# SSD decay exponentials: order of the off-diagonal blocks on the Activation engine and their waits on the Vector engine's minimum

A Trainium2 kernel in raw Bass, reviewed for correctness before it was run.

## The reference

~~~python
import jax, jax.numpy as jnp
from jax import lax
import numpy as np
D_MODEL = 1024
BATCH = 1
SEQ = 256
DEPTH = 2
DEC_BATCH = 1
DEC_SEQ = 256
PAST_LEN = 128
N_EVEN = (DEPTH + 1) // 2
N_ODD = DEPTH // 2
EPS = 1e-6
SSD_HEADS = 16
SSD_HEAD_DIM = 64
SSD_INNER = SSD_HEADS * SSD_HEAD_DIM
SSD_GROUPS = 2
SSD_HPG = SSD_HEADS // SSD_GROUPS
SSD_STATE = 128
SSD_CONV = 3
SSD_CHUNK = 128
SSD_CONV_DIM = SSD_INNER + 2 * SSD_GROUPS * SSD_STATE
MLA_HEADS = 8
MLA_Q_LORA = 256
MLA_KV_LORA = 128
MLA_NOPE = 128
MLA_ROPE = 64
MLA_V = 128
MLA_QBLOCK = 128
ROPE_THETA = 10000.0
EVEN_IN = SSD_INNER + SSD_CONV_DIM + 2 * SSD_HEADS + MLA_Q_LORA + MLA_KV_LORA + MLA_ROPE
EVEN_MIX = SSD_INNER + MLA_HEADS * MLA_V
GLA_HEADS = 4
GLA_KEY = D_MODEL // 2
GLA_VAL = D_MODEL
GLA_HK = GLA_KEY // GLA_HEADS
GLA_HV = GLA_VAL // GLA_HEADS
GLA_GATE_RANK = 16
GLA_GATE_NORM = 16.0
GLA_CHUNK = 64
ODD_IN = 2 * GLA_KEY + 2 * GLA_VAL + 2 * GLA_GATE_RANK
D_FF = 2816
FFN_CONV = 3
kernel_name = 'hybrid_ssd_mla_gla_encoder'
def rmsnorm(x, w):
    xf = x.astype(jnp.float32)
    y = xf * lax.rsqrt(jnp.mean(xf * xf, axis=-1, keepdims=True) + EPS)
    return (y * w.astype(jnp.float32)).astype(x.dtype)
def dwconv_centred(x, w, b):
    k, c = w.shape
    y = lax.conv_general_dilated(x, w[:, None, :].astype(x.dtype), window_strides=(1,),
                                 padding=[(k // 2, k // 2)],
                                 dimension_numbers=('NWC', 'WIO', 'NWC'),
                                 feature_group_count=c)
    return y + b.astype(x.dtype)
def to_chunks(t, size):
    b, s = t.shape[:2]
    return jnp.moveaxis(t.reshape((b, s // size, size) + t.shape[2:]), 1, 0)
def from_chunks(t):
    t = jnp.moveaxis(t, 0, 1)
    return t.reshape((t.shape[0], t.shape[1] * t.shape[2]) + t.shape[3:])
def flip_seq(t):
    return jnp.flip(t, axis=1)
def ssd_scan(x, dt, a, b_in, c_in):
    bsz, _, g, e, p = x.shape
    n = b_in.shape[-1]
    causal = jnp.tril(jnp.ones((SSD_CHUNK, SSD_CHUNK), dtype=bool))[None, :, :, None, None]
    def step(state, inp):
        xc, dtc, bc, cc = inp
        acum = jnp.cumsum(dtc * a, axis=1)
        diff = acum[:, :, None] - acum[:, None, :]
        decay = jnp.exp(jnp.where(causal, diff, -jnp.inf))
        cb = jnp.einsum('blgn,bsgn->blsg', cc, bc)
        scores = cb[..., None] * decay * dtc[:, None]
        y = jnp.einsum('blsge,bsgep->blgep', scores, xc)
        y = y + jnp.einsum('blgn,bgepn->blgep', cc, state) * jnp.exp(acum)[..., None]
        w_end = jnp.exp(acum[:, -1:] - acum) * dtc
        state = state * jnp.exp(acum[:, -1])[..., None, None] + jnp.einsum('bsge,bsgep,bsgn->bgepn', w_end, xc, bc)
        return state, y
    state0 = jnp.zeros((bsz, g, e, p, n), jnp.float32)
    _, ys = lax.scan(step, state0, (to_chunks(x, SSD_CHUNK), to_chunks(dt, SSD_CHUNK),
                                    to_chunks(b_in, SSD_CHUNK), to_chunks(c_in, SSD_CHUNK)))
    return from_chunks(ys)
def rope_tables(s):
    inv = 1.0 / (ROPE_THETA ** (jnp.arange(0, MLA_ROPE, 2, dtype=jnp.float32) / MLA_ROPE))
    ang = jnp.arange(s, dtype=jnp.float32)[:, None] * inv[None, :]
    return jnp.cos(ang), jnp.sin(ang)
def apply_rope(t, cos, sin):
    t1, t2 = jnp.split(t.astype(jnp.float32), 2, axis=-1)
    return jnp.concatenate([t1 * cos - t2 * sin, t1 * sin + t2 * cos], axis=-1).astype(t.dtype)
def mla_attention(q_a, kv_a, q_norm_w, w_qb, kv_norm_w, w_kvb):
    bsz, s, _ = q_a.shape
    q = jnp.einsum('bsr,rf->bsf', rmsnorm(q_a, q_norm_w), w_qb).reshape(bsz, s, MLA_HEADS, MLA_NOPE + MLA_ROPE)
    q_nope, q_rope = q[..., :MLA_NOPE], q[..., MLA_NOPE:]
    c_kv = rmsnorm(kv_a[..., :MLA_KV_LORA], kv_norm_w)
    k_rope = kv_a[..., MLA_KV_LORA:]
    cos, sin = rope_tables(s)
    q_rope = apply_rope(q_rope, cos[None, :, None], sin[None, :, None])
    k_rope = apply_rope(k_rope, cos[None], sin[None])
    w_kvb = w_kvb.reshape(MLA_KV_LORA, MLA_HEADS, MLA_NOPE + MLA_V)
    w_uk, w_uv = w_kvb[..., :MLA_NOPE], w_kvb[..., MLA_NOPE:]
    q_lat = jnp.einsum('bshd,chd->bshc', q_nope, w_uk)
    scale = (MLA_NOPE + MLA_ROPE) ** -0.5
    def block(qs):
        ql, qr = qs
        sc = jnp.einsum('bqhc,bkc->bhqk', ql, c_kv) + jnp.einsum('bqhr,bkr->bhqk', qr, k_rope)
        pr = jax.nn.softmax(sc.astype(jnp.float32) * scale, axis=-1).astype(c_kv.dtype)
        return jnp.einsum('bhqk,bkc->bqhc', pr, c_kv)
    o_lat = from_chunks(lax.map(block, (to_chunks(q_lat, MLA_QBLOCK), to_chunks(q_rope, MLA_QBLOCK))))
    o = jnp.einsum('bshc,chd->bshd', o_lat, w_uv)
    return o.reshape(bsz, s, MLA_HEADS * MLA_V)
def ssd_mla_mixer(h, w_in, conv_w, conv_b, a_log, dt_bias, d_skip, ssd_norm_w,
                  q_norm_w, w_qb, kv_norm_w, w_kvb, w_out):
    bsz, s, _ = h.shape
    f32 = jnp.float32
    proj = jnp.einsum('bsd,df->bsf', h, w_in)
    o1 = SSD_INNER
    o2 = o1 + SSD_CONV_DIM
    o3 = o2 + 2 * SSD_HEADS
    o4 = o3 + MLA_Q_LORA
    z, xbc, dt_raw, q_a, kv_a = jnp.split(proj, [o1, o2, o3, o4], axis=-1)
    xbc = jax.nn.silu(dwconv_centred(xbc, conv_w, conv_b))
    xs, b_in, c_in = jnp.split(xbc, [SSD_INNER, SSD_INNER + SSD_GROUPS * SSD_STATE], axis=-1)
    xs = xs.reshape(bsz, s, SSD_GROUPS, SSD_HPG, SSD_HEAD_DIM).astype(f32)
    b_in = b_in.reshape(bsz, s, SSD_GROUPS, SSD_STATE).astype(f32)
    c_in = c_in.reshape(bsz, s, SSD_GROUPS, SSD_STATE).astype(f32)
    dt = jax.nn.softplus(dt_raw.astype(f32).reshape(bsz, s, 2, SSD_GROUPS, SSD_HPG)
                         + dt_bias.astype(f32).reshape(2, SSD_GROUPS, SSD_HPG))
    a = -jnp.exp(a_log.astype(f32)).reshape(2, SSD_GROUPS, SSD_HPG)
    y_fwd = ssd_scan(xs, dt[:, :, 0], a[0], b_in, c_in)
    y_bwd = flip_seq(ssd_scan(flip_seq(xs), flip_seq(dt[:, :, 1]), a[1], flip_seq(b_in), flip_seq(c_in)))
    y = y_fwd + y_bwd + xs * d_skip.astype(f32).reshape(SSD_GROUPS, SSD_HPG)[:, :, None]
    gate = jax.nn.silu(z.astype(f32)).reshape(bsz, s, SSD_GROUPS, SSD_INNER // SSD_GROUPS)
    y = y.reshape(bsz, s, SSD_GROUPS, SSD_INNER // SSD_GROUPS) * gate
    y = rmsnorm(y, ssd_norm_w.reshape(SSD_GROUPS, SSD_INNER // SSD_GROUPS)).reshape(bsz, s, SSD_INNER).astype(h.dtype)
    o_mla = mla_attention(q_a, kv_a, q_norm_w, w_qb, kv_norm_w, w_kvb)
    return jnp.einsum('bsf,fd->bsd', jnp.concatenate([y, o_mla], axis=-1), w_out)
def gla_scan(q, k, v, g):
    bsz, _, nh, dk = q.shape
    dv = v.shape[-1]
    causal = jnp.tril(jnp.ones((GLA_CHUNK, GLA_CHUNK), dtype=bool))[None, :, :, None]
    def step(state, inp):
        qc, kc, vc, gc = inp
        gcum = jnp.cumsum(gc, axis=1)
        q_t = qc * jnp.exp(gcum)
        k_t = kc * jnp.exp(-gcum)
        att = jnp.where(causal, jnp.einsum('blhk,bshk->blsh', q_t, k_t), 0.0)
        o = jnp.einsum('blsh,bshv->blhv', att, vc) + jnp.einsum('blhk,bhkv->blhv', q_t, state)
        g_end = gcum[:, -1]
        state = state * jnp.exp(g_end)[..., None] + jnp.einsum('bshk,bshv->bhkv', kc * jnp.exp(g_end[:, None] - gcum), vc)
        return state, o
    state0 = jnp.zeros((bsz, nh, dk, dv), jnp.float32)
    _, os_ = lax.scan(step, state0, (to_chunks(q, GLA_CHUNK), to_chunks(k, GLA_CHUNK),
                                     to_chunks(v, GLA_CHUNK), to_chunks(g, GLA_CHUNK)))
    return from_chunks(os_)
def gla_mixer(h, w_in, w_gk2, b_gk, norm_w, w_out):
    bsz, s, _ = h.shape
    f32 = jnp.float32
    proj = jnp.einsum('bsd,df->bsf', h, w_in)
    q, k, v, g, lr = jnp.split(proj, [GLA_KEY, 2 * GLA_KEY, 2 * GLA_KEY + GLA_VAL, 2 * GLA_KEY + 2 * GLA_VAL], axis=-1)
    lr = lr.reshape(bsz, s, 2, GLA_GATE_RANK).astype(f32)
    gk = jax.nn.log_sigmoid(jnp.einsum('bsdr,drk->bsdk', lr, w_gk2.astype(f32)) + b_gk.astype(f32)) / GLA_GATE_NORM
    gk = gk.reshape(bsz, s, 2, GLA_HEADS, GLA_HK)
    q = q.reshape(bsz, s, GLA_HEADS, GLA_HK).astype(f32) * GLA_HK ** -0.5
    k = k.reshape(bsz, s, GLA_HEADS, GLA_HK).astype(f32)
    v = v.reshape(bsz, s, GLA_HEADS, GLA_HV).astype(f32)
    o = gla_scan(q, k, v, gk[:, :, 0]) + flip_seq(gla_scan(flip_seq(q), flip_seq(k), flip_seq(v), flip_seq(gk[:, :, 1])))
    o = rmsnorm(o, norm_w) * jax.nn.silu(g.reshape(bsz, s, GLA_HEADS, GLA_HV).astype(f32))
    return jnp.einsum('bsf,fd->bsd', o.reshape(bsz, s, GLA_VAL).astype(h.dtype), w_out)
def conv_ffn(h, w_in, conv_w, conv_b, w_out):
    u = dwconv_centred(jnp.einsum('bsd,df->bsf', h, w_in), conv_w, conv_b)
    gate, up = jnp.split(u, 2, axis=-1)
    return jnp.einsum('bsf,fd->bsd', jax.nn.gelu(gate, approximate=True) * up, w_out)
def trunk(x, p):
    for layer in range(DEPTH):
        i = layer // 2
        h = rmsnorm(x, p['norm_w'][layer, 0])
        if layer % 2 == 0:
            m = ssd_mla_mixer(h, p['hyb_w_in'][i], p['ssd_conv_w'][i], p['ssd_conv_b'][i], p['ssd_a_log'][i],
                              p['ssd_dt_bias'][i], p['ssd_d'][i], p['ssd_norm_w'][i], p['mla_q_norm_w'][i],
                              p['mla_w_qb'][i], p['mla_kv_norm_w'][i], p['mla_w_kvb'][i], p['hyb_w_out'][i])
        else:
            m = gla_mixer(h, p['gla_w_in'][i], p['gla_w_gk2'][i], p['gla_b_gk'][i], p['gla_norm_w'][i], p['gla_w_out'][i])
        x = x + rmsnorm(m, p['norm_w'][layer, 1])
        h = rmsnorm(x, p['norm_w'][layer, 2])
        f = conv_ffn(h, p['ffn_w_in'][layer], p['ffn_conv_w'][layer], p['ffn_conv_b'][layer], p['ffn_w_out'][layer])
        x = x + rmsnorm(f, p['norm_w'][layer, 3])
    return x
def setup_inputs(seed: int = 0) -> dict:
    key = jax.random.key(seed)
    ks = iter(jax.random.split(key, 32))
    f32 = jnp.float32
    def w(shape, fan_in):
        return jax.random.normal(next(ks), shape, f32) * fan_in ** -0.5
    def gain(shape):
        return 1.0 + 0.05 * jax.random.normal(next(ks), shape, f32)
    def small(shape):
        return 0.01 * jax.random.normal(next(ks), shape, f32)
    x_prompt = jax.random.normal(next(ks), (BATCH, SEQ, D_MODEL), f32)
    x_sample = jax.random.normal(next(ks), (DEC_BATCH, DEC_SEQ, D_MODEL), f32)
    hyb_w_in = w((N_EVEN, D_MODEL, EVEN_IN), D_MODEL)
    ssd_conv_w = w((N_EVEN, SSD_CONV, SSD_CONV_DIM), SSD_CONV)
    ssd_conv_b = small((N_EVEN, SSD_CONV_DIM))
    ssd_a_log = jnp.log(jax.random.uniform(next(ks), (N_EVEN, 2, SSD_HEADS), f32, 1.0, 16.0))
    dt0 = jnp.exp(jax.random.uniform(next(ks), (N_EVEN, 2, SSD_HEADS), f32, float(np.log(1e-3)), float(np.log(1e-1))))
    ssd_dt_bias = dt0 + jnp.log(-jnp.expm1(-dt0))
    ssd_d = 1.0 + 0.1 * jax.random.normal(next(ks), (N_EVEN, SSD_HEADS), f32)
    ssd_norm_w = gain((N_EVEN, SSD_INNER))
    mla_q_norm_w = gain((N_EVEN, MLA_Q_LORA))
    mla_w_qb = w((N_EVEN, MLA_Q_LORA, MLA_HEADS * (MLA_NOPE + MLA_ROPE)), MLA_Q_LORA)
    mla_kv_norm_w = gain((N_EVEN, MLA_KV_LORA))
    mla_w_kvb = w((N_EVEN, MLA_KV_LORA, MLA_HEADS * (MLA_NOPE + MLA_V)), MLA_KV_LORA)
    hyb_w_out = w((N_EVEN, EVEN_MIX, D_MODEL), EVEN_MIX)
    gla_w_in = w((N_ODD, D_MODEL, ODD_IN), D_MODEL)
    gla_w_gk2 = w((N_ODD, 2, GLA_GATE_RANK, GLA_KEY), GLA_GATE_RANK)
    gla_b_gk = 0.1 * jax.random.normal(next(ks), (N_ODD, 2, GLA_KEY), f32)
    gla_norm_w = gain((N_ODD, GLA_HV))
    gla_w_out = w((N_ODD, GLA_VAL, D_MODEL), GLA_VAL)
    ffn_w_in = w((DEPTH, D_MODEL, 2 * D_FF), D_MODEL)
    ffn_conv_w = w((DEPTH, FFN_CONV, 2 * D_FF), FFN_CONV)
    ffn_conv_b = small((DEPTH, 2 * D_FF))
    ffn_w_out = w((DEPTH, D_FF, D_MODEL), D_FF)
    norm_w = gain((DEPTH, 4, D_MODEL))
    return {'x_prompt': x_prompt, 'x_sample': x_sample,
            'hyb_w_in': hyb_w_in, 'ssd_conv_w': ssd_conv_w, 'ssd_conv_b': ssd_conv_b,
            'ssd_a_log': ssd_a_log, 'ssd_dt_bias': ssd_dt_bias, 'ssd_d': ssd_d, 'ssd_norm_w': ssd_norm_w,
            'mla_q_norm_w': mla_q_norm_w, 'mla_w_qb': mla_w_qb, 'mla_kv_norm_w': mla_kv_norm_w,
            'mla_w_kvb': mla_w_kvb, 'hyb_w_out': hyb_w_out,
            'gla_w_in': gla_w_in, 'gla_w_gk2': gla_w_gk2, 'gla_b_gk': gla_b_gk,
            'gla_norm_w': gla_norm_w, 'gla_w_out': gla_w_out,
            'ffn_w_in': ffn_w_in, 'ffn_conv_w': ffn_conv_w, 'ffn_conv_b': ffn_conv_b, 'ffn_w_out': ffn_w_out,
            'norm_w': norm_w}
def reference(x_prompt, x_sample, hyb_w_in, ssd_conv_w, ssd_conv_b, ssd_a_log, ssd_dt_bias, ssd_d, ssd_norm_w,
              mla_q_norm_w, mla_w_qb, mla_kv_norm_w, mla_w_kvb, hyb_w_out,
              gla_w_in, gla_w_gk2, gla_b_gk, gla_norm_w, gla_w_out,
              ffn_w_in, ffn_conv_w, ffn_conv_b, ffn_w_out, norm_w):
    params = dict(hyb_w_in=hyb_w_in, ssd_conv_w=ssd_conv_w, ssd_conv_b=ssd_conv_b, ssd_a_log=ssd_a_log,
                  ssd_dt_bias=ssd_dt_bias, ssd_d=ssd_d, ssd_norm_w=ssd_norm_w,
                  mla_q_norm_w=mla_q_norm_w, mla_w_qb=mla_w_qb, mla_kv_norm_w=mla_kv_norm_w,
                  mla_w_kvb=mla_w_kvb, hyb_w_out=hyb_w_out,
                  gla_w_in=gla_w_in, gla_w_gk2=gla_w_gk2, gla_b_gk=gla_b_gk, gla_norm_w=gla_norm_w,
                  gla_w_out=gla_w_out, ffn_w_in=ffn_w_in, ffn_conv_w=ffn_conv_w, ffn_conv_b=ffn_conv_b,
                  ffn_w_out=ffn_w_out, norm_w=norm_w)
    y_prompt = trunk(x_prompt, params)
    y_sample = trunk(x_sample, params)
    return (y_prompt, y_sample)
_drawn_inputs = setup_inputs
def setup_inputs(seed=0):
    import zlib
    import numpy as np
    out = dict(_drawn_inputs(seed))
    spreads = {}
    factors = {'ssd_conv_b': 13.257,
     'mla_q_norm_w': 7.316,
     'mla_kv_norm_w': 4.346,
     'ffn_conv_b': 4.053,
     'ssd_d': 4.194,
     'ssd_norm_w': 4.375}
    for name, (base, spread) in spreads.items():
        noise = np.random.default_rng([zlib.crc32(name.encode()), seed]).standard_normal(out[name].shape)
        drawn = base * np.exp(spread * noise) if base else spread * noise
        out[name] = __import__('jax').numpy.asarray(drawn.astype(out[name].dtype))
    for name, factor in factors.items():
        out[name] = (out[name] * factor).astype(out[name].dtype)
    return out
~~~

## The kernel before

This version failed with a data race:

~~~text
PsumBankConflict: PSUM bank conflict (core 0): Activation READ(bank2) and the earlier DVE READ(bank2) both use PSUM bank 2, partitions 0-31, and nothing orders them: the earlier instruction is DVE instruction #107 and engine Activation is only synchronized with DVE instructions through #106. Two engines may not access one 2048-byte PSUM bank within the same 32-partition quadrant at the same time, reads included and whether or not their bytes overlap (here partitions 0-127 on DVE and 0-127 on Activation): the bank is one single-ported RAM per partition and the hardware does not arbitrate. On trn2 the NEFF runs to completion and NRT reports TRAINIUM_NC_ERROR_TYPE_PSUM_COLLISION (NRT_EXEC_COMPLETED_WITH_ERR, code 1004), a colliding read can return corrupted data and a colliding Activation or DVE write is mostly dropped; measured for every pairing of a PE write, an Activation read or write and a DVE read or write in one block, clean across quadrants and across banks. Order the two with a semaphore wait, or put them on different banks. (neuron-cc's scheduler fences such pairs, in a pass concourse does not run; Tile serializes the accesses to each PSUM bank.)
Prior Instruction I-3336 : DVE TensorTensor wait:S[a_mm]>=2 out=[dt.float32@ebuf0_set+128:[[1536, 128], [768, 2], [512, 2], [1, 128]]] in=[dt.float32@bank2_set:[[512, 128], [1, 512]], dt.float32@cols_set:[[512, 128], [128, 4], [0, 128]]] op=AluOpType.min  update:S[ssd_min]++1
[cut]
~~~

Parts that the change does not touch are left out, as marked.

~~~python
from contextlib import ExitStack
import concourse.bass as bass
import numpy as np
from concourse import mybir
F32, F32R = mybir.dt.float32, mybir.dt.float32r
ACT, ALU, AX = mybir.ActivationFunctionType, mybir.AluOpType, mybir.AxisListType
P = 128
D = 1024
KD = D // P
SEQ, NREQ = 256, 2
T = SEQ * NREQ
NBLK = T // P
EPS = 1e-6
HEADS, HDIM = 16, 64
GHEADS = 8
QLORA, NOPE, ROPE, MHEADS = 256, 128, 64, 8
QSCALE = float(NOPE + ROPE) ** -0.5
GLA_HEADS, CH = 4, 64
NCH = SEQ // CH
GK_NORM = 1.0 / 16.0
QG = float(P) ** -0.5
FF = 2816 // P
FOUT_PARTS = (8, 7, 7)
STREAM = [("hin", 24, (KD,)), ("mla", 8, (6, 4)), ("hout", 16, (KD,)), ("fin0", 2 * FF, (KD,)), ("fout0", 24, FOUT_PARTS),
# ... lines 25 to 30 left out
TOTAL = _at
SLOTS, MORE_SLOTS = 4, 6
WIDE = [(BASE["hout"] + 4, BASE["gin"] + 9), (BASE["gout"] + 3, TOTAL)]
# ... lines 34 to 51 left out
SLOT, AFTER, LOADS, SPLIT_AT = _slots()
LATE = {0: (7,), 1: (7,), 2: (6, 7), 3: (7,)}
EARLY = {k: KD - len(c) for k, c in LATE.items()}
GROUP = {0: 4, 1: 3, 2: 4}
OUT = {0: ("hout", 2), 1: ("fout0", 3), 2: ("gout", 1), 3: ("fout1", 3)}
PAIRS = KD // 2
TURN = {0: 2, 1: 3, 2: 2, 3: 4}
GROUPED = {2: 4}
PCOLS = {}
# ... lines 61 to 65 left out
NPARAM = _at
CCOLS = {"ident": 0, "maskF": 128, "maskB": 512, "rot": 896, "seldup": 1024, "selrot": 1152}
NCONST = 1280
def build_program(nc, x_in, w_stream, w_gk, params, consts, rope, glac, out):
    ctx = ExitStack()
    with ctx:
        sems = {}
        def sem(name):
            if name not in sems:
                sems[name] = ctx.enter_context(nc.semaphore(name))
            return sems[name]
        def sb(name, cols, dtype=F32, stack=ctx, parts=P):
            return stack.enter_context(nc.sbuf_tensor(name, [parts, cols], dtype))
# ... lines 79 to 195 left out
        bank = [ctx.enter_context(nc.psum_tensor(f"bank{i}", [P, T], F32)) for i in range(8)]
# ... lines 197 to 208 left out
        PER_FFN = {"fin_u": 2 * FF, "fin_mid": 2 * FF, "fin_taps": 4 * FF, "fin_gelu": FF, "fin_prod": FF, "fin_hi": FF,
                   "fin_lo": FF}
        PER_OUT = {"out_m": lambda k: EARLY[k] + 2 * len(LATE[k]), "out_sq": lambda k: EARLY[k],
                   "out_acc": lambda k: EARLY[k] - 1, "out_late": lambda k: len(LATE[k]),
                   "out_lsq": lambda k: 2 * len(LATE[k])}
        PER_HALF = {name: NREQ for name in ("out_ss", "out_sd", "out_rs", "out_dg", "out_sp")}
        PER_HALF |= {"res_t": NREQ * PAIRS, "res_x": NREQ * PAIRS}
        PER_NORM = {"res_hi": NREQ * KD, "res_lo": NREQ * KD, "res_sq": NREQ * PAIRS, "res_red": NREQ, "res_ss": 1,
# ... lines 217 to 324 left out
        def pe_out_sums(pe, k, r):
            pe.wait_ge(sem("out_acc"), of("out_acc", k) + EARLY[k] - 1)
            pe.wait_ge(sem("out_lsq"), of("out_lsq", k) + len(LATE[k]) * (r + 1))
            for b in (2 * r, 2 * r + 1):
                parts = [sqacc] + [cbuf[2 + i] for i in range(len(LATE[k]))]
                for i, part in enumerate(parts):
                    last = nc.tensor.matmul(bank[7][:, b:b + 1], part[:, b * P:(b + 1) * P], ones[:, 0:1],
                                            start=i == 0, stop=i == len(parts) - 1)
# ... lines 333 to 362 left out
        def act_out(act, k, m_tile, between=None):
# ... lines 364 to 378 left out
            def late(r):
                for i, c in enumerate(LATE[k]):
                    if r == 0:
                        act.wait_ge(sem("out_late"), of("out_late", k) + i + 1)
# ... lines 383 to 599 left out
        SIDE = 6
# ... lines 601 to 618 left out
                block(j)
            pe_dt_turn(pe)
            pe_mla_squares(pe)
            for j in range(2 * SIDE, 24):
                block(j)
                if 0 <= j - TURN0 < NBLK:
                    pe_x_turn(pe, j - TURN0)
                if j == 21:
                    pe.wait_ge(sem("hin_u"), 21)
                    pe_spread(pe, 0, True)
                    pe_spread(pe, 1, True)
                if j == 22:
                    pe_spread(pe, 2)
        def act_hin(act):
            base = BASE["hin"]
            def conv(t, ft):
                for u in range(2):
                    c = 2 * t + u - 4
                    act.wait_ge(sem("hin_u"), 2 * t + u + 1)
                    if c >= 2:
                        act.wait_ge(sem("hin_silu"), c - 1)
                    nc.scalar.activation(cbuf[u][:], ubuf[u][:], ACT.Identity, bias=prm("cb", c),
                                         scale=prm("cw", 12 + c)).then_inc(sem("hin_mid"), 1)
                for u in range(2):
                    c = 2 * t + u - 4
                    his(act, base + 2 * t + u)
                    act.wait_ge(sem("hin_taps"), 2 * c + 2)
                    nc.scalar.activation(ck(xbc, c), cbuf[u][:], ACT.Silu).then_inc(sem("hin_silu"), 1)
            def gate(j):
                his(act, base + j)
                if j == 22:
                    act_exps(act, 2)
                act.wait_ge(sem("hin_u"), j + 1)
                nc.scalar.activation(ck(zbuf, j - 16), ubuf[j % 2][:], ACT.Silu).then_inc(sem("hin_zsilu"), 1)
            his(act, base)
            act_res_rstd(act, -1, base + 1)
            act_dt(act)
            his(act, base + 2)
            his(act, base + 3)
            act_mla_squares(act)
            turns(act, CONV0, SIDE, conv)
            act_mla_deviation(act)
            act.wait_ge(sem("dt_dve"), 9)
            act.dma_start(at_both[64:128, :].bitcast(F32), at_lo[:].bitcast(F32)).then_inc(sem("at_in"), 16)
            turns(act, SIDE, Z0, conv)
            for j in range(2 * Z0, 24):
                gate(j)
                i = j - TURN0
                if 0 <= i < NBLK:
                    act.wait_ge(sem("xs_T"), 2 * i + 1)
                    nc.scalar.activation(xtok[0][:, i * T:(i + 1) * T], bank[4][:],
                                         ACT.Copy).then_inc(sem("xtok_act"), 1)
                if j == 21:
                    act_exps(act, 0)
                    act_exps(act, 1)
        def dve_hin(dve):
            base = BASE["hin"]
            for j in range(4):
                dve.wait_ge(mm, base + j + 1)
                scaled(dve, ck(mq, j), hbank(j)).then_inc(sem("hin_u"), 1)
                if j == 1:
                    dve_dt_first(dve)
            dve_dt(dve)
            def conv(t, ft):
                for u in range(2):
                    c = 2 * t + u - 4
                    dve.wait_ge(mm, base + 2 * t + u + 1)
                    if c >= 2:
                        dve.wait_ge(sem("hin_taps"), 2 * c - 2)
                    scaled(dve, ubuf[u][:], hbank(2 * t + u)).then_inc(sem("hin_u"), 1)
                for u in range(2):
                    c = 2 * t + u - 4
                    dve_taps(dve, ubuf[u], cbuf[u], "cw", 12, c, "hin_mid", "hin_taps", c)
            turns(dve, CONV0, SIDE, conv)
            dve_dt_by_token(dve)
            turns(dve, SIDE, Z0, conv)
            dve.wait_ge(sem("cst_in"), 16)
            dve.wait_ge(sem("ident_in"), 16)
            for j in range(2 * Z0, 24):
                u = j % 2
                dve.wait_ge(mm, base + j + 1)
                if j < 2 * Z0 + 2:
                    dve.wait_ge(sem("hin_taps"), 22 + 2 * u)
                else:
                    dve.wait_ge(sem("hin_zsilu"), j - 17)
                scaled(dve, ubuf[u][:], hbank(j)).then_inc(sem("hin_u"), 1)
                if j < 2 * Z0 + 2:
                    dve_mla_rstd(dve, u)
                if 0 <= j - TURN0 < NBLK:
                    dve_x_turn(dve, j - TURN0)
                if j == 20:
                    dve.wait_ge(sem("cb_set"), 16)
                if j == 21:
                    dve_least(dve, 0)
                    dve_least(dve, 1)
                    dve_mask(dve, 0)
                if j == 22:
                    dve_mask(dve, 1)
                    dve_least(dve, 2)
                    dve_mask(dve, 2)
        def pool_hin(pool):
            for at in range(BASE["hin"], BASE["hin"] + 22):
                los(pool, at)
            pool.wait_ge(sem("cb_set"), 16)
            pool_mask(pool, 0)
            pool_mask(pool, 1)
            los(pool, BASE["hin"] + 22)
            pool_mask(pool, 2)
        group_rstd = [rstd, sqacc]
        dt_f, dta_f, a_f = (ebuf[0][0:64, i * T:(i + 1) * T] for i in range(3))
        u_f = dta_f
        DT_LEAST = 1e-30
        def act_dt(act):
            act.wait_ge(sem("hin_u"), 1)
            nc.scalar.activation(cbuf[2][0:64, :], mq[0:64, 0:T], ACT.Abs,
                                 bias=prm("dtb")[0:64]).then_inc(sem("dt_act"), 1)
            act.wait_ge(sem("dt_act"), 1)
            nc.scalar.activation(cbuf[2][0:64, :], cbuf[2][0:64, :], ACT.Exp, scale=-1.0).then_inc(sem("dt_act"), 1)
            nc.scalar.activation(small[0:64, 0:1], prm("alog")[0:64], ACT.Exp).then_inc(sem("dt_act"), 1)
            act.wait_ge(sem("dt_act"), 3)
            nc.scalar.activation(cbuf[3][0:64, :], cbuf[2][0:64, :], ACT.Ln,
                                 bias=ones[0:64, 0:1]).then_inc(sem("dt_act"), 1)
            act.wait_ge(sem("dt_dve"), 2)
            nc.scalar.activation(cbuf[2][0:64, :], dt_f, ACT.Ln).then_inc(sem("dt_act"), 1)
        def dve_dt_first(dve):
            dve.wait_ge(sem("hin_u"), 1)
            nc.vector.tensor_scalar(dt_f, mq[0:64, 0:T], prm("dtb")[0:64], DT_LEAST, ALU.add, ALU.max).then_inc(
                sem("dt_dve"), 1)
        def dve_dt(dve):
            def step(ins):
                ins.then_inc(sem("dt_dve"), 1)
            def done(k):
                dve.wait_ge(sem("dt_dve"), k)
            dve.wait_ge(sem("dt_act"), 4)
            done(1)
            step(nc.vector.tensor_tensor(dt_f, dt_f, cbuf[3][0:64, :], ALU.add))
            done(2)
            step(nc.vector.tensor_scalar(dta_f, dt_f, small[0:64, 0:1], -1.0, ALU.mult, ALU.mult))
            done(3)
            for r in range(NREQ):
                f = slice(r * SEQ, (r + 1) * SEQ)
                step(nc.vector.tensor_tensor_scan(out=a_f[0:32, f], data0=ones[0:32, 0:SEQ], data1=dta_f[0:32, f],
                                                  initial=0.0, op0=ALU.mult, op1=ALU.add))
                step(nc.vector.tensor_tensor_scan(out=a_f[32:64, f][:, ::-1], data0=ones[32:64, 0:SEQ],
                                                  data1=dta_f[32:64, f][:, ::-1],
                                                  initial=0.0, op0=ALU.mult, op1=ALU.add))
            done(7)
            step(nc.vector.tensor_copy(at_both[0:64, :], a_f))
            done(8)
            step(nc.vector.tensor_tensor(at_lo[:], a_f, at_both[0:64, :].bitcast(F32), ALU.subtract))
            dve.wait_ge(sem("dt_act"), 5)
            step(nc.vector.tensor_tensor(u_f, cbuf[2][0:64, :], a_f, ALU.subtract))
        def dve_dt_by_token(dve):
            dve.wait_ge(sem("dt_T"), 1)
            nc.vector.tensor_copy(cols[:], bank[2][:]).then_inc(sem("dt_dve"), 1)
        def pe_dt_turn(pe):
            pe.wait_ge(sem("dt_dve"), 10)
            for b in range(NBLK):
                for w, src in enumerate((a_f, u_f)):
                    last = nc.tensor.transpose(bank[2][:, b * P + w * 64:b * P + w * 64 + 64],
                                               src[:, b * P:(b + 1) * P], ident[0:64, 0:64])
            last.then_inc(sem("dt_T"), 1)
        def pe_x_turn(pe, i):
            if i == 0:
                pe.wait_ge(sem("hin_silu"), 12)
            else:
                pe.wait_ge(sem("xtok_act"), i)
                pe.wait_ge(sem("xtok_dve"), i)
            for half in range(2):
                for c in range(4):
                    last = nc.tensor.transpose(bank[4 + half][:, c * P:(c + 1) * P],
                                               ck(xbc, half * 4 + c)[:, i * P:(i + 1) * P], ident[:])
                last.then_inc(sem("xs_T"), 1)
            g, r = i // 2, i % 2
            if i:
                pe.wait_ge(sem("cb_set"), 4 * i)
            if i < 2:
                pe.wait_ge(sem("mla_sd"), 2)
            for s in range(2):
                last = nc.tensor.matmul(bank[6][:, s * SEQ:(s + 1) * SEQ],
                                        ck(xbc, 8 + g)[:, r * SEQ + s * P:r * SEQ + (s + 1) * P],
                                        ck(xbc, 10 + g)[:, r * SEQ:(r + 1) * SEQ], start=True, stop=True)
            last.then_inc(sem("cb_mm"), 1)
        def dve_x_turn(dve, i):
            g, r = i // 2, i % 2
            dve.wait_ge(sem("xs_T"), 2 * i + 2)
            nc.vector.tensor_copy(xtok[1][:, i * T:(i + 1) * T], bank[5][:]).then_inc(sem("xtok_dve"), 1)
            dve.wait_ge(sem("cb_mm"), i + 1)
            for d, a, b, s0, to in ((0, 0, 256, 0, 128), (0, 256, 384, 384, 640), (1, 0, 128, 0, 0),
                                    (1, 128, 384, 256, 384)):
                at = (2 * g + r) * HEAD_COLS + to
                nc.vector.tensor_tensor(cbm[:, at:at + b - a], bank[6][:, s0:s0 + b - a],
                                        con("maskB" if d else "maskF", 384)[:, a:b],
                                        ALU.mult).then_inc(sem("cb_set"), 1)
            if i == 0:
                dve_mla_scale(dve)
            if i == 2:
                for h in (slice(0, 64), slice(64, 128)):
                    nc.vector.tensor_copy(ident_r[h, :], ident[h, h]).then_inc(sem("ident_r_set"), 1)
        HEAD_COLS = 768
        OFF = tuple((r, d, 1 - d, 256 + 128 * d) for r in range(NREQ) for d in range(2))
        OWN = tuple((r, d, s, 512 * s + P * (1 - d)) for r in range(NREQ) for s in range(2) for d in range(2))
        def own_parts(t, r):
            return t.rearrange("p (r s x) -> p r s x", r=NREQ, s=3)[:, r, 0::2]
        def pool_mask(pool, n):
            e = ebuf[n % 4][:].rearrange("p (r x) -> p r x", r=NREQ)[:, :, 256:512]
            m = cbm[:, (n // 8) * 3 * T:(n // 8 + 1) * 3 * T]
            pool.wait_ge(sem("ssd_exp"), 12 * n + 4)
            nc.gpsimd.tensor_tensor(e, e, m.rearrange("p (r x) -> p r x", r=NREQ)[:, :, 256:512],
                                    ALU.mult).then_inc(sem("ssd_mb"), 1)
            e = own_parts(ebuf[n % 4][:], 1)
            pool.wait_ge(sem("ssd_exp"), 12 * n + 12)
            nc.gpsimd.tensor_tensor(e, e, own_parts(m, 1), ALU.mult).then_inc(sem("ssd_mb"), 1)
        def group_adds(c):
            return c - c // 4
        def pool_ssd(pool):
            def add_square(c):
                pool.wait_ge(sem("ssd_sq"), c + 1)
                if c % 4:
                    if c % 4 > 1:
                        pool.wait_ge(sem("ssd_acc"), group_adds(c) - 1)
                    acc = group_rstd[c // 4]
                    nc.gpsimd.tensor_tensor(acc[:], acc[:], sqbuf[c % 2][:], ALU.add).then_inc(sem("ssd_acc"), 1)
            los(pool, BASE["mla"] - 1)
            for n in range(3, HEADS):
                pool_mask(pool, n)
                if n % 2 == 0 and n >= 6:
                    add_square((n - 6) // 2)
            for c in range(KD - 3, KD):
                add_square(c)
        def abank(n, d):
            return bank[2 * (1 - n % 2) + d]
        def dve_least(dve, n):
            dve.wait_ge(sem("a_mm"), 2 * n + 2)
            if n >= 4:
                dve.wait_ge(sem("y_mm"), n - 3)
            a_s = cols[:].rearrange("p (r s w n) -> p r s w n", r=NREQ, s=2, w=2)[:, :, :, 0]
            for d in range(2):
                e = ebuf[n % 4][:].rearrange("p (r x) -> p r x", r=NREQ)[:, :, P * (1 - d):P * (1 - d) + 640]
                nc.vector.tensor_tensor(e.rearrange("p r (s x) -> p r s x", x=P)[:, :, 0::4],
                                        abank(n, d)[:].rearrange("p (r s x) -> p r s x", r=NREQ, s=2),
                                        a_s[:, :, :, 32 * d + n].unsqueeze(3).broadcast_to([P, NREQ, 2, P]),
                                        ALU.min).then_inc(sem("ssd_min"), 1)
        def dve_mask(dve, n):
            dve.wait_ge(sem("ssd_exp"), 12 * n + 8)
            e = own_parts(ebuf[n % 4][:], 0)
            nc.vector.tensor_tensor(e, e, own_parts(cbm[:, (n // 8) * 3 * T:(n // 8 + 1) * 3 * T], 0),
                                    ALU.mult).then_inc(sem("ssd_m"), 1)
        def dve_ssd(dve):
            def gated(c):
                dve.wait_ge(sem("y_mm"), 2 * c + 2)
                nc.vector.scalar_tensor_tensor(out=ck(xbc, c), in0=ck(xbc, c), scalar=prm("dskip", c),
                                               in1=bank[4 + c % 2][:], op0=ALU.mult, op1=ALU.add).then_inc(
                                                   sem("ssd_y"), 1)
                dve.wait_ge(sem("ssd_y"), 2 * c + 1)
                nc.vector.tensor_tensor(ck(zbuf, c), ck(zbuf, c), ck(xbc, c), ALU.mult).then_inc(sem("ssd_y"), 1)
            for n in range(HEADS):
                if n + 3 < HEADS:
                    dve_least(dve, n + 3)
                if 1 <= n < HEADS - 2:
                    dve_mask(dve, n + 2)
                if n % 2 == 0 and n:
                    gated((n - 2) // 2)
            dve_mla_low(dve)
            dve_mla_rotated(dve)
            gated(KD - 1)
        def dve_group_rstd(dve, g):
            dve.wait_ge(sem("ssd_sd"), g + 1)
            nc.vector.reciprocal(group_rstd[g][:], group_rstd[g][:]).then_inc(sem("ssd_rs"), 1)
        def act_exps(act, n):
            act.wait_ge(sem("a_mm"), 2 * n + 2)
            if n == 0:
                act.wait_ge(sem("dt_dve"), 11)
            if n >= 4:
                act.wait_ge(sem("y_mm"), n - 3)
            for r, d, s, at in OFF + OWN:
                if (r, d, s, at) == OWN[0]:
                    act.wait_ge(sem("ssd_min"), 2 * n + 2)
                e = ebuf[n % 4][:, r * HEAD_COLS + at:r * HEAD_COLS + at + P]
                own = at < 256 or at >= 512
                nc.scalar.activation(e, e if own else abank(n, d)[:, r * SEQ + P * (1 - s):r * SEQ + P * (2 - s)],
                                     ACT.Exp, bias=cols[:, bass.ds((2 * r + s) * P + 64 + 32 * d + n, 1)]).then_inc(
                                         sem("ssd_exp"), 1)
        def act_ssd(act):
            def square(c):
                act.wait_ge(sem("ssd_y"), 2 * c + 2)
                if c >= 3:
                    act.wait_ge(sem("ssd_acc"), group_adds(c - 2))
                nc.scalar.activation(group_rstd[c // 4][:] if c % 4 == 0 else sqbuf[c % 2][:], ck(zbuf, c),
                                     ACT.Square).then_inc(sem("ssd_sq"), 1)
            for n in range(3, HEADS):
                act_exps(act, n)
                if n % 2 and n >= 5:
                    square((n - 5) // 2)
            act_mla_prep(act)
            square(KD - 2)
            square(KD - 1)
        def act_group_deviation(act):
            for g in range(2):
                act.wait_ge(sem("ssd_ss"), g + 1)
                nc.scalar.activation(group_rstd[g][:], bank[6 + g][:], ACT.Sqrt, bias=prm("eps"),
                                     scale=2.0 / D).then_inc(sem("ssd_sd"), 1)
        def beside(n):
            return () if n == 0 else (KD - 2, KD - 1) if n == MHEADS - 1 else (n - 1,)
        def dve_ssd_norm(dve, c):
            dve.wait_ge(sem("ssd_rs"), c // 4 + 1)
            nc.vector.tensor_tensor(ck(zbuf, c), ck(zbuf, c), group_rstd[c // 4][:], ALU.mult).then_inc(
                sem("ssd_n"), 1)
        def act_ssd_high(act, c):
            act.wait_ge(sem("ssd_n"), c + 1)
            nc.scalar.activation(ck(xw_hi, c), ck(zbuf, c), ACT.Copy, scale=prm("ssdn", c)).then_inc(
                sem("ssd_hi"), 1)
        def dve_ssd_low(dve, c):
            dve.wait_ge(sem("ssd_hi"), c + 1)
            nc.vector.scalar_tensor_tensor(out=ck(xw_lo, c), in0=ck(zbuf, c), scalar=prm("ssdn", c),
                                           in1=ck(xw_hi, c).bitcast(F32), op0=ALU.mult,
                                           op1=ALU.subtract).then_inc(sem("ssd_lo"), 1)
        def pe_spread(pe, n, first=False):
            v = n % 2
            if first:
                pe.wait_ge(sem("ident_r_set"), 2)
                pe.wait_ge(sem("dt_dve"), 11)
                pe.wait_ge(sem("at_in"), 16)
            else:
                pe.wait_ge(sem("ssd_exp"), 12 * n - 20)
                pe.wait_ge(sem("ssd_min"), 2 * n - 2)
            for d in range(2):
                pick = ident_r[:, 32 * d + n:32 * d + n + 1].to_broadcast([P, P])
                nc.tensor.matmul(abank(v, d)[:], pick, at_both[:], start=True, stop=True).then_inc(sem("a_mm"), 1)
        def pe_ssd(pe):
            def y(n):
                c, u = n // 2, n % 2
                if n == 0:
                    pe.wait_ge(sem("xtok_act"), NBLK)
                    pe.wait_ge(sem("xtok_dve"), NBLK)
                pe.wait_ge(sem("ssd_m"), n + 1)
                pe.wait_ge(sem("ssd_mb"), 2 * n + 2)
                if c >= 2 and u == 0:
                    pe.wait_ge(sem("ssd_y"), 2 * c - 3)
                for r in range(NREQ):
                    for i, (s, l0, at, w) in enumerate(((0, 0, 128, 256), (1, 0, 384, 256), (0, 0, 0, 128),
                                                        (1, P, 640, 128))):
                        e_at, x_at = r * HEAD_COLS + at, (2 * r + s) * T + (c % 4) * P + u * HDIM
                        last = nc.tensor.matmul(bank[4 + c % 2][u * HDIM:(u + 1) * HDIM,
                                                                r * SEQ + l0:r * SEQ + l0 + w],
                                                xtok[c // 4][:, x_at:x_at + HDIM], ebuf[n % 4][:, e_at:e_at + w],
                                                start=i == 0, stop=i == 3)
                last.then_inc(sem("y_mm"), 1)
            for n in range(HEADS):
                if n + 3 < HEADS:
                    pe_spread(pe, n + 3)
                if n == HEADS - 1:
                    pe_mla_prep(pe)
                y(n)
                if n == 14:
                    pe.wait_ge(sem("hin_u"), 24)
                    pe.wait_ge(sem("ssd_acc"), 3)
                    nc.tensor.matmul(bank[6][:], ones[:, 0:P], group_rstd[0][:], start=True, stop=True).then_inc(
                        sem("ssd_ss"), 1)
        def act_mla_squares(act):
            act.wait_ge(sem("hin_u"), 4)
            for i in range(3):
                nc.scalar.activation(ebuf[1][:, i * T:(i + 1) * T], ck(mq, 1 + i), ACT.Square).then_inc(
                    sem("mla_sq"), 1)
        def act_mla_deviation(act):
            act.wait_ge(sem("dt_dve"), 10)
            for i, n in enumerate((P, QLORA)):
                act.wait_ge(sem("mla_ss"), i + 1)
                nc.scalar.activation(cbuf[2 + i][:], bank[6 + i][:], ACT.Sqrt, bias=prm("eps"),
                                     scale=1.0 / n).then_inc(sem("mla_sd"), 1)
        def pe_mla_squares(pe):
            pe.wait_ge(sem("mla_sq"), 3)
            sq = [ebuf[1][:, i * T:(i + 1) * T] for i in range(3)]
            nc.tensor.matmul(bank[6][:], ones[:, 0:P], sq[0], start=True, stop=True).then_inc(sem("mla_ss"), 1)
            nc.tensor.matmul(bank[7][:], ones[:, 0:P], sq[1], start=True, stop=False)
            nc.tensor.matmul(bank[7][:], ones[:, 0:P], sq[2], start=False, stop=True).then_inc(sem("mla_ss"), 1)
        def dve_mla_rstd(dve, i):
            dve.wait_ge(sem("mla_sd"), i + 1)
            nc.vector.reciprocal(cbuf[2 + i][:], cbuf[2 + i][:]).then_inc(sem("mla_rs"), 1)
        def dve_mla_scale(dve):
            for i in range(3):
                dve.wait_ge(sem("mla_rs"), min(i, 1) + 1)
                nc.vector.tensor_tensor(ck(mq, 1 + i), ck(mq, 1 + i), cbuf[2 + min(i, 1)][:],
                                        ALU.mult).then_inc(sem("mla_n"), 1)
        def act_mla_prep(act):
            act.wait_ge(sem("mla_n"), 3)
            act.wait_ge(sem("ssd_y"), 8)
            for i in range(2):
                nc.scalar.activation(ck(qn_hi, i), ck(mq, 2 + i), ACT.Copy, scale=prm("qn", i)).then_inc(
                    sem("mla_hi"), 1)
            act.wait_ge(sem("ssd_y"), 12)
            nc.scalar.activation(ckv_hi[:], ck(mq, 1), ACT.Copy, scale=prm("kvn")).then_inc(sem("mla_hi"), 1)
        def dve_mla_low(dve):
            for i, (dst, src, w) in enumerate(((ck(qn_lo, 0), ck(qn_hi, 0), prm("qn", 0)),
                                               (ck(qn_lo, 1), ck(qn_hi, 1), prm("qn", 1)),
                                               (ckv_lo[:], ckv_hi[:], prm("kvn")))):
                dve.wait_ge(sem("mla_hi"), i + 1)
                nc.vector.scalar_tensor_tensor(out=dst, in0=ck(mq, 1 + (i + 1) % 3), scalar=w, in1=src.bitcast(F32),
                                               op0=ALU.mult, op1=ALU.subtract).then_inc(sem("mla_lo"), 1)
        def pe_mla_prep(pe):
            pe.wait_ge(sem("ssd_exp"), 12 * HEADS - 20)
            pe.wait_ge(sem("ssd_min"), 2 * HEADS - 2)
            nc.tensor.matmul(bank[2][:], con("seldup"), ck(mq, 0), start=True, stop=True)
            nc.tensor.matmul(bank[3][:], con("selrot"), ck(mq, 0), start=True, stop=True).then_inc(sem("mla_kr"), 1)
        def dve_mla_rotated(dve):
            dve.wait_ge(sem("rope_in"), 16)
            dve.wait_ge(sem("mla_kr"), 1)
            for i in range(2):
                nc.vector.tensor_tensor(kr_part[i][:], bank[2 + i][:], cosin[:, i * T:(i + 1) * T],
                                        ALU.mult).then_inc(sem("mla_kd"), 1)
        def dve_mla_prep(dve):
            dve.wait_ge(sem("mla_kd"), 2)
            dve.wait_ge(sem("ssd_y"), 16)
            for u in range(2):
                on = slice(64 * u, 64 * u + 64)
                nc.vector.tensor_tensor(kre[u][on, :], kr_part[0][on, :], kr_part[1][on, :],
                                        ALU.add).then_inc(sem("mla_kd"), 1)
        def pe_mla(pe):
            base = BASE["mla"]
            def made(i, e):
                return 6 * i + e
            def queries(i, u):
                if u:
                    pe.wait_ge(sem("mla_act"), made(i, 4))
                else:
                    pe.wait_ge(w_lo, base + 2 * i + 1)
                    if i:
                        pe.wait_ge(sem("mla_act"), made(i, 0))
                    else:
                        pe.wait_ge(sem("mla_lo"), 3)
                product(pe, base + 2 * i, bank[u][:], qn_hi, qn_lo, kts=2, w0=2 * u, last_of_block=False,
                        wait=False).then_inc(sem("mla_g"), 1)
            def keys(i, u):
                if u:
                    pe.wait_ge(sem("mla_rope"), i + 1)
                else:
                    pe.wait_ge(w_lo, base + 2 * i + 2)
                    if i:
                        pe.wait_ge(sem("mla_act"), made(i, -1))
                product(pe, base + 2 * i + 1, bank[1 - u][:], ckv_hi, ckv_lo, kts=1, w0=u, last_of_block=False,
                        wait=False, frees_last=u == 1).then_inc(sem("mla_g"), 1)
            def by_token(i):
                s = SLOT[base + 2 * i + 1]
                for e in range(2):
                    pe.wait_ge(sem("mla_act"), made(i, 1 + e))
                    for h in range(2):
                        blk = 2 * e + h
                        o = bank[e][:, h * 256:(h + 1) * 256]
                        tok = slice(blk * P, (blk + 1) * P)
                        nc.tensor.matmul(o, ckv_hi[:, tok], whi[s][:, 2 * P:4 * P], start=True, stop=False)
                        nc.tensor.matmul(o, ckv_lo[:, tok], whi[s][:, 2 * P:4 * P], start=False, stop=False)
                        last = nc.tensor.matmul(o, ckv_hi[:, tok], wlo[s][:, 2 * P:4 * P], start=False, stop=True)
                    last.then_inc(sem("mla_g"), 1)
            def rope(i):
                pe.wait_ge(sem("mla_act"), made(i, 3))
                product(pe, base + 2 * i, bank[0][:], qn_hi, qn_lo, kts=2, w0=4, last_of_block=False,
                        wait=False).then_inc(sem("mla_g"), 1)
            def rotated(i):
                if i:
                    pe.wait_ge(sem("mla_pT_act"), 2 * i - 1)
                else:
                    pe.wait_ge(sem("ssd_y"), 13)
                pe.wait_ge(sem("mla_rope"), i + 1)
                nc.tensor.matmul(bank[4][:], con("rot"), ubuf[0][:], start=True, stop=True).then_inc(sem("mla_g"), 1)
            def even_part(i):
                queries(i, 0)
                keys(i, 0)
            def odd_part(i):
                rope(i)
                queries(i, 1)
                keys(i, 1)
                rotated(i)
            def scores(n):
                i, u = n // 2, n % 2
                pe.wait_ge(sem("mla_act"), made(i, 6 if u else 2))
                pe.wait_ge(sem("mla_qr"), 3 * i + 3)
                if n:
                    pe.wait_ge(sem("mla_exp"), 4 * n)
# ... lines 1097 to 1364 left out
        CARRIES = 18
        def dve_carries(dve):
            chunks = gl[:].rearrange("p (d i c x) -> p d i c x", d=2, i=GLA_HEADS * NREQ, c=NCH)
            pairs = carry[:].rearrange("p (d i j) -> p d i j", d=2, j=8)
            for d in range(2):
# ... lines 1370 to 1372 left out
                nc.vector.tensor_copy(pairs[:, d, :, other:other + 1], chunks[:, d, :, c, x:x + 1]).then_inc(
                    sem("carry_set"), 2)
            for i, (src, j) in enumerate(((0, 0), (1, 2), (2, 5))):
                for d in range(2):
                    c, x = (src, CH - 1) if d == 0 else (3 - src, 0)
# ... lines 1378 to 1457 left out
        KK_FREE = {4: 1, 5: 2, 6: 5, 7: 4}
# ... lines 1459 to 1917 left out
def _constants():
# ... lines 1919 to 1934 left out
    table = [np.tile(np.tile(t(ang).T.astype(f32), (4, 1)), (1, NREQ)) for t in (np.cos, np.sin)]
    gmask = np.tile((np.arange(T + CH) % CH != 0).astype(f32), (P, 1))
    return cst, np.concatenate(table, 1), np.concatenate([gmask, f32(QG) * up, f32(QG) * up.T], 1)
def kernel(**inputs):
# ... lines 1939 to 1945 left out
    for name, a in data.items():
        arrays[f"in_{name}"] = np.ascontiguousarray(a)
        aps[name] = nc.dram_tensor(f"in_{name}", a.shape, F32, kind="ExternalInput").ap()
    out = nc.dram_tensor("out_y", (P, KD * T), F32, kind="ExternalOutput").ap()
# ... lines 1950 to 1955 left out
~~~

## The change

For each head, the Vector engine takes a minimum over the diagonal blocks of two PSUM banks, and the Activation engine exponentiates the off-diagonal blocks straight from the same banks. The change walks the off-diagonal blocks direction by direction. Before the first read of each direction's bank it waits for that direction's minimum, so the two engines never use one bank at once. The number of `ssd_exp` increments per head and the points at which consumers wait stay as they were.

~~~diff
--- before.py
+++ after.py
@@ -815,9 +815,9 @@
             if i == 2:
                 for h in (slice(0, 64), slice(64, 128)):
                     nc.vector.tensor_copy(ident_r[h, :], ident[h, h]).then_inc(sem("ident_r_set"), 1)
         HEAD_COLS = 768
-        OFF = tuple((r, d, 1 - d, 256 + 128 * d) for r in range(NREQ) for d in range(2))
+        OFF = tuple((r, d, 1 - d, 256 + 128 * d) for d in range(2) for r in range(NREQ))
         OWN = tuple((r, d, s, 512 * s + P * (1 - d)) for r in range(NREQ) for s in range(2) for d in range(2))
         def own_parts(t, r):
             return t.rearrange("p (r s x) -> p r s x", r=NREQ, s=3)[:, r, 0::2]
         def pool_mask(pool, n):
@@ -890,11 +890,11 @@
             if n == 0:
                 act.wait_ge(sem("dt_dve"), 11)
             if n >= 4:
                 act.wait_ge(sem("y_mm"), n - 3)
-            for r, d, s, at in OFF + OWN:
-                if (r, d, s, at) == OWN[0]:
-                    act.wait_ge(sem("ssd_min"), 2 * n + 2)
+            for i, (r, d, s, at) in enumerate(OFF + OWN):
+                if i in (0, 2):
+                    act.wait_ge(sem("ssd_min"), 2 * n + d + 1)
                 e = ebuf[n % 4][:, r * HEAD_COLS + at:r * HEAD_COLS + at + P]
                 own = at < 256 or at >= 512
                 nc.scalar.activation(e, e if own else abank(n, d)[:, r * SEQ + P * (1 - s):r * SEQ + P * (2 - s)],
                                      ACT.Exp, bias=cols[:, bass.ds((2 * r + s) * P + 64 + 32 * d + n, 1)]).then_inc(
~~~

## The check

The check is the build for the chip, then a run in the instruction-level simulator with its race detector on. The run must end, and the outputs must be finite and agree with the reference within bounds. The ways it can end:

A. it passes
B. a data race: two accesses to the same memory (SBUF, PSUM or DRAM) that nothing orders, a PSUM bank conflict among them
C. a semaphore race: a wait that different increments can meet, or an increment or clear that is not ordered with a wait and can change what the wait sees
D. deadlock or hang: instructions wait on each other for ever, whether the build finds the cycle, the simulator stops, or the run times out
E. NaN or inf turns up in an output or on the way
F. wrong values: finite, but they differ from the reference by more than the check allows
G. a read of memory that was never written or still holds another tile's data, or an access out of bounds
H. the build refuses the kernel: no space, an operand or instruction that the hardware rules do not allow, or a check of the builder such as low-precision accumulation
I. the chip stops the program with an error

## The review, before the run

**Bank sharing between DVE and ACT.** `abank(n, d)` is bank 2+d for even n and bank d for odd n. `dve_least` reads `abank(n, 0)`, then `abank(n, 1)`, with one `ssd_min` increment each. The new `OFF` order is (r0,d0), (r1,d0), (r0,d1), (r1,d1). At i=0 the wait is 2n+1 and at i=2 it is 2n+2, so each ACT read follows the minimum on its own bank. While DVE works on d=1, ACT reads only the d=0 bank. The reported conflict is closed.

**PSUM reuse.** `pe_spread(n)` waits for `ssd_exp` 12n-20 = 12(n-2)+4, the four OFF reads of head n-2, and for `ssd_min` 2n-2, both its minima. `pe_mla_prep` waits for 172 and 30, the same points for head 14. The first `pe_spread` write of bank 2 waits for `dt_dve` 11, which is the `cols` copy. These hold.

**Counts.** Each head still gives 12 `ssd_exp` increments. `pool_mask` waits at +4 and +12 and `dve_mask` at +8. OFF fills 256:512 for both requests, and OWN still goes request by request. Only DVE increments `ssd_min`, in order. These are safe.

**Deadlock.** OWN of head n already needed `ssd_min` 2n+2. `dve_least(n)` needs `a_mm` 2n+2 and `y_mm` n-3. These rest on earlier heads and never on OFF of head n. In `hin`, `dve_least(0)` and `dve_least(1)` precede `dve_mask(0)`, and `dve_least(2)` precedes `dve_mask(2)`. No cycle appears.

**ebuf.** DVE's minima write 0:256 and 512:768, while OFF writes 256:512. Reuse after four heads is covered by `y_mm` n-3. This is safe.

**Indices of the OFF blocks: least trusted.** The layout of 256:512 follows from two places.
- `dve_x_turn` has `(0, 0, 256, 0, 128)`, so columns 256:384 hold direction 0, source block 0, destination block 1. `(1, 128, 384, 256, 384)` puts direction 1, source 1, destination 0 at 384:512.
- `pe_ssd` agrees: `(0, 0, 128, 256)` multiplies source 0 by columns 128:384, and `(1, 0, 384, 256)` multiplies source 1 by 384:640.

So the source block must be s = d. The tuple is `(r, d, 1 - d, 256 + 128 * d)`, and the loop unpacks its third entry as `s`. The bias takes `(2 * r + s) * P + 64 + ...`, the `u` column of source block s. The data slice takes `P * (1 - s)`, destination block 1-s. OWN uses the same field as a source. With d=0 the code computes source 1 into destination 0 and stores it where source 0 into destination 1 belongs. The value 1-d would fit a destination index, but both uses treat it as a source. The change keeps this expression and only swaps the loops.

**Size of the error.** For d=0, `a_f` is a forward cumulative sum of negative terms and `u_f` is ln dt - a. The exponent is a(l) - a(s) + ln dt with l in the first block and s in the second, hence a(l) - a(s) is positive. The true block has a negative exponent, and OFF has no minimum to cap it.

exp(a_log) lies in 1..16, and dt averages about 1.65·dt0 with dt0 in 0.001..0.1. For exp(a_log)=8 and dt0=0.05 the rate is about 0.66 per token. Over 255 tokens that is about 168, beyond fp32 exp's limit near 88.

Overflow at the far corner needs exp(a_log)·dt0 above roughly 0.22. That should hold for about a quarter of the 32 head-direction pairs. Direction 1 is mirrored and overflows too.

Infinity times `cbm` stays infinite, since masking cannot hide a block that the layout treats as fully causal. Sums of infinities of both signs in `y` give NaN. The group norm then spreads it over all channels of its group for the affected tokens.

**Other numerics.** The OWN blocks use the minimum and match their sources, so they are bounded.

Chances: A 4%, B 7%, C 1%, D 2%, E 77%, F 7%, G 1%, H 1%, I 0%.

Forecast: E

## The result

The version produced NaN or inf.

~~~text
NonfiniteError: dt.float32@bank2_set:[[512, 128], [1, 128]]_acted has 10808 nonfinite elements, 65.966796875%
~~~

## The repair

A later version passed the same check. Against the failing version:

~~~diff
--- before.py
+++ after.py
@@ -810,19 +810,19 @@
                 nc.vector.tensor_tensor(cbm[:, at:at + b - a], bank[6][:, s0:s0 + b - a],
                                         con("maskB" if d else "maskF", 384)[:, a:b],
                                         ALU.mult).then_inc(sem("cb_set"), 1)
             if i == 0:
                 dve_mla_scale(dve)
             if i == 2:
                 for h in (slice(0, 64), slice(64, 128)):
                     nc.vector.tensor_copy(ident_r[h, :], ident[h, h]).then_inc(sem("ident_r_set"), 1)
         HEAD_COLS = 768
-        OFF = tuple((r, d, 1 - d, 256 + 128 * d) for d in range(2) for r in range(NREQ))
+        OFF = tuple((r, d, d, 256 + 128 * d) for d in range(2) for r in range(NREQ))
         OWN = tuple((r, d, s, 512 * s + P * (1 - d)) for r in range(NREQ) for s in range(2) for d in range(2))
         def own_parts(t, r):
             return t.rearrange("p (r s x) -> p r s x", r=NREQ, s=3)[:, r, 0::2]
         def pool_mask(pool, n):
             e = ebuf[n % 4][:].rearrange("p (r x) -> p r x", r=NREQ)[:, :, 256:512]
             m = cbm[:, (n // 8) * 3 * T:(n // 8 + 1) * 3 * T]
             pool.wait_ge(sem("ssd_exp"), 12 * n + 4)
             nc.gpsimd.tensor_tensor(e, e, m.rearrange("p (r x) -> p r x", r=NREQ)[:, :, 256:512],
                                     ALU.mult).then_inc(sem("ssd_mb"), 1)
~~~

## Why

The fault is the third field of `OFF = tuple((r, d, 1 - d, 256 + 128 * d) ...)`. The loop in `act_exps` unpacks it as `s` and treats it as the source block in two places. The bias is `cols` at `(2 * r + s) * P + 64 + 32 * d + n`, which is u = ln dt - a for the tokens of block `s`. The data slice starts at `r * SEQ + P * (1 - s)`, which is the cumulative sum a over the other block, the destination.

The rest of the code expects source `d`. `dve_x_turn` fills `cbm` from `(0, 0, 256, 0, 128)`, so columns 256:384 hold direction 0, source 0, destination 1. `pe_ssd` multiplies source 0 by columns 128:384 and source 1 by 384:640. With `1 - d`, direction 0 instead computes source 1 into destination 0 and stores it there.

The message fits the first OFF entry. `bank2_set:[[512, 128], [1, 128]]` carries no offset, so it is columns 0:128 of bank 2. `abank(n, d)` is bank 2 for even n and d=0, and `P * (1 - s)` is 0 only for s=1. With r=0 that is `(0, 0, 1, 256)`.

For direction 0, `a_f` is a forward running sum of `dta_f`, which is dt·exp(a_log) times -1, so it falls with time. The exponent a(l) - a(s) + ln dt, with l in the first block and s in the second, grows with the distance s - l, which runs from 1 to 255. Fp32 exp overflows near 88.7.

The block has 16384 elements, and 10808 of them are 65.97%. At a uniform rate, that share means distances above about 105 overflow. The decay is then somewhat over 0.8 per token, within what the drawn `a_log` and `dt_bias` can give. No minimum caps these entries: `own` is false for columns 256:512, so the activation reads the PSUM bank directly.

The change under review did not create the fault. The version before had the same `1 - d`; its run stopped at the PSUM bank conflict. Reordering the loops and splitting the `ssd_min` wait let the run reach the overflow.

The repair changes one thing, `1 - d` to `d`. For d=0 the source is now block 0 and the destination block 1; for d=1 the reverse, and `a_f[32:64]` is summed backwards. In both cases a(l) - a(s) is not positive, so the exponential is at most dt. The block also lands where `cbm` and `pe_ssd` read it.

This is a cure and not a clamp: the correct block is now computed, and the later version passed the comparison with the reference. The loop order, the test `if i in (0, 2)` and the wait on `2 * n + d + 1` are untouched. They use `d` and not `s`, so the ordering between the Vector and Activation engines is the same in both versions.

The evidence does not settle which even head was reported, or whether the outputs would have been nonfinite, since the tool stopped at the activation. Lines that are left out might hold another 128-column activation on bank 2, but the one-line repair and its passing run make that unlikely.

## On a chip

Yes. By the code, the decay blocks between the two 128-token halves would be computed for the wrong source and destination, so the results would be wrong on a chip too. The value that the chip's `Exp` gives for a large finite argument is not stated in anything shown, so infinities there are an expectation and the wrong blocks are certain.

## The review in hindsight

The review named the cause and chose the right letter. The deciding step was to read the `cbm` layout out of `dve_x_turn`, check it against the tuples in `pe_ssd`, and conclude "So the source block must be s = d" while the tuple said `1 - d`. It then worked out the sign and the size of the exponent, which separated nonfinite values from merely wrong ones. It also saw that the change "keeps this expression and only swaps the loops".

Its closing path, through `cbm`, sums in `y` and the group norm, was not reached: the tool objected to the activation's own result on bank 2. That leaves the forecast untouched. Its finding that the bank conflict was closed holds as well, since the later version kept those waits and passed.

## What to carry to other kernels

When a run stops at a race, the values behind it are still unchecked; review the arithmetic of the lines that the race fix touches, including expressions it carries over unchanged. For a tuple of block indices, settle which field is source and which is destination from the consumers, and test one entry by hand. For an exponential of a difference of cumulative sums, work out the sign at the far corner: a swapped source and destination turns a decay into growth, which can overflow where nothing caps the exponent.
